# Spreading the rotary rotation of the attention layer's query tiles over several attention steps on the Vector engine

A Trainium2 kernel in raw Bass, reviewed for correctness before it was run.

## The reference

~~~python
import jax, jax.numpy as jnp
from jax import lax
import numpy as np
D_MODEL = 1024
BATCH = 1
SEQ = 1024
DEPTH = 4
DEC_BATCH = 8
DEC_SEQ = 1
PAST_LEN = 1024
PAGE_SIZE = 128
N_MIXERS = 3
N_LAYERS_A = (DEPTH + 2) // 3
N_LAYERS_B = (DEPTH + 1) // 3
N_LAYERS_C = DEPTH // 3
NORM_EPS = 1e-6
LN_EPS = 1e-5
A_EXPAND = 2
D_A = A_EXPAND * D_MODEL
CHUNK = 128
A_GROUPS = 4
HEAD_DIM = 64
N_HEADS = D_MODEL // HEAD_DIM
N_KV_HEADS = N_HEADS // 8
Q_PER_KV = N_HEADS // N_KV_HEADS
WINDOW = 128
ROPE_THETA = 10000.0
D_RNN = D_MODEL
C_BLOCKS = 4
C_BLOCK_W = D_RNN // C_BLOCKS
CONV_W = 4
LRU_C = 8.0
kernel_name = 'hybrid_gmlp_swa_rglru_decode_step'
def rms_norm(x, g):
    xf = x.astype(jnp.float32)
    y = xf * lax.rsqrt(jnp.mean(xf * xf, axis=-1, keepdims=True) + NORM_EPS)
    return (y * g.astype(jnp.float32)).astype(x.dtype)
def layer_norm(x, g, b):
    xf = x.astype(jnp.float32)
    mu = jnp.mean(xf, axis=-1, keepdims=True)
    var = jnp.mean(jnp.square(xf - mu), axis=-1, keepdims=True)
    y = (xf - mu) * lax.rsqrt(var + LN_EPS)
    return (y * g.astype(jnp.float32) + b.astype(jnp.float32)).astype(x.dtype)
def rope(x, pos):
    half = HEAD_DIM // 2
    inv_freq = ROPE_THETA ** (-jnp.arange(half, dtype=jnp.float32) / half)
    ang = pos.astype(jnp.float32)[:, None] * inv_freq[None, :]
    cos = jnp.cos(ang)[:, None, :]
    sin = jnp.sin(ang)[:, None, :]
    xf = x.astype(jnp.float32)
    x1, x2 = xf[..., :half], xf[..., half:]
    return jnp.concatenate([x1 * cos - x2 * sin, x2 * cos + x1 * sin], axis=-1).astype(x.dtype)
def sink_softmax(scores, mask, sinks):
    s = jnp.where(mask, scores.astype(jnp.float32), -jnp.inf)
    sink = sinks.astype(jnp.float32)[..., None, None]
    m = jnp.maximum(jnp.max(s, axis=-1, keepdims=True), sink)
    e = jnp.exp(s - m)
    return e / (jnp.sum(e, axis=-1, keepdims=True) + jnp.exp(sink - m))
def mixer_a(h, w_in, ln_g, ln_b, w_s, b_s, w_out):
    bsz, t_len, _ = h.shape
    u, v, g = jnp.split(h @ w_in, 3, axis=-1)
    u = jax.nn.gelu(u)
    v = layer_norm(jax.nn.gelu(v), ln_g, ln_b)
    n_chunks = -(-t_len // CHUNK)
    pad = n_chunks * CHUNK - t_len
    vc = jnp.pad(v, ((0, 0), (0, pad), (0, 0))).reshape(bsz, n_chunks, CHUNK, A_GROUPS, D_A // A_GROUPS)
    causal = jnp.tril(jnp.ones((CHUNK, CHUNK), dtype=bool))
    ws = jnp.where(causal[None], w_s, 0.0)
    mixed = jnp.einsum('gts,bnsgc->bntgc', ws, vc) + b_s.T[None, None, :, :, None]
    mixed = mixed.reshape(bsz, n_chunks * CHUNK, D_A)[:, :t_len]
    out = (u * mixed * jax.nn.silu(g)) @ w_out
    return out, v
def project_b(h, w_in):
    bsz, t_len, _ = h.shape
    qd, kd = N_HEADS * HEAD_DIM, N_KV_HEADS * HEAD_DIM
    z = h @ w_in
    q = z[..., :qd].reshape(bsz, t_len, N_HEADS, HEAD_DIM)
    k = z[..., qd:qd + kd].reshape(bsz, t_len, N_KV_HEADS, HEAD_DIM)
    v = z[..., qd + kd:qd + 2 * kd].reshape(bsz, t_len, N_KV_HEADS, HEAD_DIM)
    g = z[..., qd + 2 * kd:]
    return q, k, v, g
def mixer_b_prompt(h, w_in, sinks, w_out):
    bsz, t_len, _ = h.shape
    q, k, v, g = project_b(h, w_in)
    pos = jnp.arange(t_len, dtype=jnp.int32)
    q, k = rope(q, pos), rope(k, pos)
    nb = t_len // WINDOW
    qb = q.reshape(bsz, nb, WINDOW, N_KV_HEADS, Q_PER_KV, HEAD_DIM)
    kb = k.reshape(bsz, nb, WINDOW, N_KV_HEADS, HEAD_DIM)
    vb = v.reshape(bsz, nb, WINDOW, N_KV_HEADS, HEAD_DIM)
    prev = lambda a: jnp.pad(a, ((0, 0), (1, 0), (0, 0), (0, 0), (0, 0)))[:, :-1]
    kk = jnp.concatenate([prev(kb), kb], axis=2)
    vv = jnp.concatenate([prev(vb), vb], axis=2)
    scores = jnp.einsum('bnqkgd,bnskd->bnkgqs', qb, kk) * (HEAD_DIM ** -0.5)
    blk = jnp.arange(nb)[:, None, None]
    qpos = blk * WINDOW + jnp.arange(WINDOW)[None, :, None]
    kpos = (blk - 1) * WINDOW + jnp.arange(2 * WINDOW)[None, None, :]
    mask = (kpos <= qpos) & (qpos - kpos <= WINDOW) & (kpos >= 0)
    p = sink_softmax(scores, mask[None, :, None, None], sinks.reshape(N_KV_HEADS, Q_PER_KV))
    o = jnp.einsum('bnkgqs,bnskd->bnqkgd', p.astype(vv.dtype), vv).reshape(bsz, t_len, N_HEADS * HEAD_DIM)
    out = (o * jax.nn.silu(g)) @ w_out
    keep = min(WINDOW, t_len)
    return out, k[:, t_len - keep:], v[:, t_len - keep:]
def mixer_b_sample(h, buf_k, buf_v, w_in, sinks, w_out):
    bsz, t_len, _ = h.shape
    wb = buf_k.shape[1]
    q, k, v, g = project_b(h, w_in)
    qpos = PAST_LEN + jnp.arange(t_len, dtype=jnp.int32)
    q, k = rope(q, qpos), rope(k, qpos)
    kk = jnp.concatenate([buf_k.astype(k.dtype), k], axis=1)
    vv = jnp.concatenate([buf_v.astype(v.dtype), v], axis=1)
    kpos = jnp.concatenate([PAST_LEN - wb + jnp.arange(wb, dtype=jnp.int32), qpos])
    qg = q.reshape(bsz, t_len, N_KV_HEADS, Q_PER_KV, HEAD_DIM)
    scores = jnp.einsum('btkgd,bskd->bkgts', qg, kk) * (HEAD_DIM ** -0.5)
    mask = (kpos[None, :] <= qpos[:, None]) & (qpos[:, None] - kpos[None, :] <= WINDOW)
    p = sink_softmax(scores, mask, sinks.reshape(N_KV_HEADS, Q_PER_KV))
    o = jnp.einsum('bkgts,bskd->btkgd', p.astype(vv.dtype), vv).reshape(bsz, t_len, N_HEADS * HEAD_DIM)
    out = (o * jax.nn.silu(g)) @ w_out
    keep = min(WINDOW, wb + t_len)
    return out, kk[:, wb + t_len - keep:], vv[:, wb + t_len - keep:]
def mixer_c(h, conv_buf, h0, pos, w_in, conv_w, conv_b, w_a, b_a, w_x, b_x, lam, w_out):
    bsz, t_len, _ = h.shape
    xr, g = jnp.split(h @ w_in, 2, axis=-1)
    xpad = jnp.concatenate([conv_buf.astype(xr.dtype), xr], axis=1)
    xc = conv_b + xpad[:, 0:t_len] * conv_w[0]
    for tap in range(1, CONV_W):
        xc = xc + xpad[:, tap:tap + t_len] * conv_w[tap]
    new_conv = xpad[:, t_len:]
    xblk = xc.reshape(bsz, t_len, C_BLOCKS, C_BLOCK_W)
    r = jax.nn.sigmoid(jnp.einsum('btnc,ncd->btnd', xblk, w_a).reshape(bsz, t_len, D_RNN) + b_a)
    i_gate = jax.nn.sigmoid(jnp.einsum('btnc,ncd->btnd', xblk, w_x).reshape(bsz, t_len, D_RNN) + b_x)
    log_a = -LRU_C * r.astype(jnp.float32) * jax.nn.softplus(-lam.astype(jnp.float32))
    a = jnp.exp(log_a)
    mult = jnp.sqrt(-jnp.expm1(2.0 * log_a))
    mult = jnp.where((pos == 0)[None, :, None], 1.0, mult)
    bterm = mult * (i_gate * xc).astype(jnp.float32)
    bterm = bterm.at[:, 0].add(a[:, 0] * h0.astype(jnp.float32))
    def combine(left, right):
        a1, b1 = left
        a2, b2 = right
        return a1 * a2, a2 * b1 + b2
    _, hs = lax.associative_scan(combine, (a, bterm), axis=1)
    out = (hs.astype(h.dtype) * jax.nn.silu(g)) @ w_out
    return out, new_conv, hs[:, -1]
def setup_inputs(seed: int = 0) -> dict:
    key = jax.random.key(seed)
    ks = jax.random.split(key, 32)
    f32 = jnp.float32
    def nrm(k, shape, scale):
        return jax.random.normal(k, shape, f32) * scale
    w_buf = min(WINDOW, PAST_LEN)
    qkvg = 2 * N_HEADS * HEAD_DIM + 2 * N_KV_HEADS * HEAD_DIM
    u = jax.random.uniform(ks[29], (N_LAYERS_C, D_RNN), f32, 0.9, 0.999)
    base = u ** (1.0 / LRU_C)
    c_lam = jnp.log(base) - jnp.log1p(-base)
    return {
        'x_prompt': nrm(ks[0], (BATCH, SEQ, D_MODEL), 1.0),
        'x_sample': nrm(ks[1], (DEC_BATCH, DEC_SEQ, D_MODEL), 1.0),
        'cache_b_k': nrm(ks[2], (N_LAYERS_B, DEC_BATCH, w_buf, N_KV_HEADS, HEAD_DIM), 1.0),
        'cache_b_v': nrm(ks[3], (N_LAYERS_B, DEC_BATCH, w_buf, N_KV_HEADS, HEAD_DIM), 1.0),
        'state_c_conv': nrm(ks[4], (N_LAYERS_C, DEC_BATCH, CONV_W - 1, D_RNN), 1.0),
        'state_c_h': nrm(ks[5], (N_LAYERS_C, DEC_BATCH, D_RNN), 0.5),
        'norm_pre': 1.0 + nrm(ks[6], (DEPTH, D_MODEL), 0.02),
        'norm_post': 1.0 + nrm(ks[7], (DEPTH, D_MODEL), 0.02),
        'a_w_in': nrm(ks[8], (N_LAYERS_A, D_MODEL, 3 * D_A), D_MODEL ** -0.5),
        'a_ln_g': 1.0 + nrm(ks[9], (N_LAYERS_A, D_A), 0.02),
        'a_ln_b': nrm(ks[10], (N_LAYERS_A, D_A), 0.02),
        'a_w_s': nrm(ks[11], (N_LAYERS_A, A_GROUPS, CHUNK, CHUNK), CHUNK ** -0.5),
        'a_b_s': 1.0 + nrm(ks[12], (N_LAYERS_A, A_GROUPS, CHUNK), 0.02),
        'a_w_out': nrm(ks[13], (N_LAYERS_A, D_A, D_MODEL), D_A ** -0.5),
        'b_w_in': nrm(ks[14], (N_LAYERS_B, D_MODEL, qkvg), D_MODEL ** -0.5),
        'b_sinks': nrm(ks[15], (N_LAYERS_B, N_HEADS), 1.0),
        'b_w_out': nrm(ks[16], (N_LAYERS_B, N_HEADS * HEAD_DIM, D_MODEL), (N_HEADS * HEAD_DIM) ** -0.5),
        'c_w_in': nrm(ks[17], (N_LAYERS_C, D_MODEL, 2 * D_RNN), D_MODEL ** -0.5),
        'c_conv_w': nrm(ks[18], (N_LAYERS_C, CONV_W, D_RNN), CONV_W ** -0.5),
        'c_conv_b': nrm(ks[19], (N_LAYERS_C, D_RNN), 0.02),
        'c_w_a': nrm(ks[20], (N_LAYERS_C, C_BLOCKS, C_BLOCK_W, C_BLOCK_W), C_BLOCK_W ** -0.5),
        'c_b_a': nrm(ks[21], (N_LAYERS_C, D_RNN), 0.02),
        'c_w_x': nrm(ks[22], (N_LAYERS_C, C_BLOCKS, C_BLOCK_W, C_BLOCK_W), C_BLOCK_W ** -0.5),
        'c_b_x': nrm(ks[23], (N_LAYERS_C, D_RNN), 0.02),
        'c_lam': c_lam,
        'c_w_out': nrm(ks[24], (N_LAYERS_C, D_RNN, D_MODEL), D_RNN ** -0.5),
    }
def reference(x_prompt, x_sample, cache_b_k, cache_b_v, state_c_conv, state_c_h,
              norm_pre, norm_post,
              a_w_in, a_ln_g, a_ln_b, a_w_s, a_b_s, a_w_out,
              b_w_in, b_sinks, b_w_out,
              c_w_in, c_conv_w, c_conv_b, c_w_a, c_b_a, c_w_x, c_b_x, c_lam, c_w_out):
    xp, xs = x_prompt, x_sample
    pos_p = jnp.arange(xp.shape[1], dtype=jnp.int32)
    pos_s = PAST_LEN + jnp.arange(xs.shape[1], dtype=jnp.int32)
    a_v_s = []
    b_kp, b_vp, b_ks, b_vs = [], [], [], []
    c_cp, c_hp, c_cs, c_hs = [], [], [], []
    for i in range(DEPTH):
        kind, j = i % N_MIXERS, i // N_MIXERS
        hp = rms_norm(xp, norm_pre[i])
        hs = rms_norm(xs, norm_pre[i])
        if kind == 0:
            yp, _ = mixer_a(hp, a_w_in[j], a_ln_g[j], a_ln_b[j], a_w_s[j], a_b_s[j], a_w_out[j])
            ys, vs = mixer_a(hs, a_w_in[j], a_ln_g[j], a_ln_b[j], a_w_s[j], a_b_s[j], a_w_out[j])
            a_v_s.append(vs)
        elif kind == 1:
            yp, kp, vp = mixer_b_prompt(hp, b_w_in[j], b_sinks[j], b_w_out[j])
            ys, ks_, vs_ = mixer_b_sample(hs, cache_b_k[j], cache_b_v[j], b_w_in[j], b_sinks[j], b_w_out[j])
            b_kp.append(kp); b_vp.append(vp); b_ks.append(ks_); b_vs.append(vs_)
        else:
            yp, cp, hlp = mixer_c(hp, jnp.zeros((hp.shape[0], CONV_W - 1, D_RNN), hp.dtype),
                                  jnp.zeros((hp.shape[0], D_RNN), jnp.float32), pos_p,
                                  c_w_in[j], c_conv_w[j], c_conv_b[j], c_w_a[j], c_b_a[j],
                                  c_w_x[j], c_b_x[j], c_lam[j], c_w_out[j])
            ys, cs, hls = mixer_c(hs, state_c_conv[j], state_c_h[j], pos_s,
                                  c_w_in[j], c_conv_w[j], c_conv_b[j], c_w_a[j], c_b_a[j],
                                  c_w_x[j], c_b_x[j], c_lam[j], c_w_out[j])
            c_cp.append(cp); c_hp.append(hlp); c_cs.append(cs); c_hs.append(hls)
        xp = xp + rms_norm(yp, norm_post[i])
        xs = xs + rms_norm(ys, norm_post[i])
    new_a_v_sample = jnp.stack(a_v_s)
    new_b_k_prompt = jnp.stack(b_kp)
    new_b_v_prompt = jnp.stack(b_vp)
    new_b_k_sample = jnp.stack(b_ks)
    new_b_v_sample = jnp.stack(b_vs)
    new_c_conv_prompt = jnp.stack(c_cp)
    new_c_h_prompt = jnp.stack(c_hp)
    new_c_conv_sample = jnp.stack(c_cs)
    new_c_h_sample = jnp.stack(c_hs)
    return (xp, xs, new_a_v_sample, new_b_k_prompt, new_b_v_prompt, new_b_k_sample, new_b_v_sample,
            new_c_conv_prompt, new_c_h_prompt, new_c_conv_sample, new_c_h_sample)
_drawn_inputs = setup_inputs
def setup_inputs(seed=0):
    import zlib
    import numpy as np
    out = dict(_drawn_inputs(seed))
    spreads = {}
    factors = {'a_ln_g': 2.811,
     'a_ln_b': 2.839,
     'a_b_s': 3.085,
     'b_sinks': 3.856,
     'c_b_a': 8.0,
     'c_b_x': 7.028}
    for name, (base, spread) in spreads.items():
        noise = np.random.default_rng([zlib.crc32(name.encode()), seed]).standard_normal(out[name].shape)
        drawn = base * np.exp(spread * noise) if base else spread * noise
        out[name] = __import__('jax').numpy.asarray(drawn.astype(out[name].dtype))
    for name, factor in factors.items():
        out[name] = (out[name] * factor).astype(out[name].dtype)
    return out
~~~

## The kernel before

This version passed the check below.

Parts that the change does not touch are left out, as marked.

~~~python
from contextlib import ExitStack
import numpy as np
import concourse.bass as bass
from concourse import mybir
F32 = mybir.dt.float32
F32R = mybir.dt.float32r
ALU = mybir.AluOpType
ACT = mybir.ActivationFunctionType
AX = mybir.AxisListType
P = 128
D = 1024
KT = D // P
T = 1024
NS = 8
NT = T + NS
CH = 3
CW = NT // CH
TILE = NT * 4
DA = 2048
MA = DA // P
NH, HD, NKV = 16, 64, 2
WIN = 128
NBLK = T // WIN
CONV = 4
NEG = -1e30
W_RING = 3
SCALE = HD ** -0.5
A_EARLY = 3
LAST = KT - 3
TRIPLE = ((0, 0), (1, 0), (2, 0), (0, 1), (0, 2), (1, 1), (2, 1), (1, 2), (2, 2))
SQ_RING = 15
X_PARTS = (4, 2, 2)
N_UNITS = (3 * MA + 2 * KT) * 2 + (2 * KT + 2 + KT) + (2 * KT + 4 + KT)
# ... lines 34 to 47 left out
PER_LAYER = {
# ... lines 49 to 58 left out
def build(nc, io):
    with ExitStack() as ctx:
        def sem(name):
            return ctx.enter_context(nc.semaphore(name))
        base = (nc.sbuf_base + 31) // 32 * 32
        W_AT = base
        X_AT = W_AT + 3 * 2 * 4096
        R_AT = [X_AT + KT * TILE, X_AT + KT * TILE + MA * TILE]
        S_AT = R_AT[1] + MA * TILE
        END = nc.sbuf_usable_end
# ... lines 69 to 107 left out
        ps = ctx.enter_context(nc.psum_tensor("ps", [P, 8, 512], F32))
# ... lines 109 to 125 left out
        for i, kind in enumerate("abca"):
            L = Layer()
            L.i, L.kind, L.j = i, kind, i // 3
            hreg = [0, 1, 0, 1][i]
            H_AT, O_AT = R_AT[hreg], R_AT[1 - hreg]
# ... lines 131 to 173 left out
            if kind == "b":
# ... lines 175 to 186 left out
                rope_at = o
                L.cos = at(n + "cos", o, [P, NT]); o += TILE
                L.sin = at(n + "sin", o, [P, NT]); o += TILE
                L.sw = at(n + "sw", o, [P, NT]); o += TILE
                L.mask = at(n + "mask", o, [P, 2, 2 * WIN]); o += 4 * WIN * 4
                L.v8 = at(n + "v8", o, [P, P]); o += 512
# ... lines 193 to 211 left out
                L.ss = at(n + "ss", rope_at + 2 * TILE + NS * 32 * 4, [P, 2, WIN + 1])
                L.Rq, L.rope_in, L.sw_done, L.k_rot, L.vf_done, L.v_tr = s("Rq"), s("rope_in"), s("sw_done"), s("k_rot"), s("vf_done"), s("v_tr")
                L.vtok_done, L.kout, L.at_in, L.kset, L.rotated = s("vtok_done"), s("kout"), s("at_in"), s("kset"), s("rotated")
                L.S, L.B, L.X, L.C, L.TP, L.PC = s("S"), s("B"), s("X"), s("C"), s("TP"), s("PC")
                L.PV, L.Dy, L.Hh, L.Lo, L.zs, L.ssS, L.ssE = s("PV"), s("Dy"), s("Hh"), s("Lo"), s("zs"), s("ssS"), s("ssE")
# ... lines 217 to 297 left out
        STEPS = 4 * NBLK
        LATE = 30
        HALF = KT // 2
        STEP_PIECES = {0: ((2, 0, KT),), 1: ((3, 0, HALF),), 2: ((3, HALF, KT), (4, 0, KT)),
# ... lines 302 to 322 left out
        def _(sp):
# ... lines 324 to 349 left out
            def layer_loads(L):
# ... lines 351 to 357 left out
                if L.kind == "b":
                    sp.dma_start(L.sin[:], io["sin"]).then_inc(L.rope_in.sem, 16)
                    sp.dma_start(L.cos[:], io["cos"]).then_inc(L.rope_in.sem, 16)
                    sp.dma_start(L.mask[:], io["mask"]).then_inc(L.at_in.sem, 16)
                    sp.dma_start(L.sink[:], io["sink"].partition_broadcast(P).rearrange("p o h -> p (o h)")).then_inc(L.at_in.sem, 16)
# ... lines 363 to 371 left out
            def q_swap(L, j, m):
                sp.wait_ge(*L.in_done.at(j + 1))
                sp.wait_ge(*L.rotated.at(m))
                for a in range(4):
                    b = a ^ 1
                    sp.dma_start(L.sw[32 * a:32 * a + 32, :], L.q[32 * b:32 * b + 32, m, :]).then_inc(L.sw_done.sem, 16)
            u = 2
            for L, prev in zip(layers, [None] + layers):
                while u < L.u1:
# ... lines 381 to 413 left out
                    if L.kind == "b" and u == L.u0 + 18:
                        sp.wait_ge(*L.rotated.at(KT))
                        sp.dma_start(L.kc[:, :, 0:WIN], io["kcb"]).then_inc(L.at_in.sem, 16)
                        sp.dma_start(L.vc[:], io["vct"].rearrange("b s f -> s b f")).then_inc(L.at_in.sem, 16)
# ... lines 418 to 434 left out
        def _(pool):
# ... lines 436 to 444 left out
            LA, LB, LC, LZ = layers
# ... lines 446 to 449 left out
        def _(pe):
            def product(slot, w, hi, lo, ready=None, free=None, between=None):
                for k in range(KT):
                    if ready is not None:
                        pe.wait_ge(*ready(k))
                    for t, (wt, mv) in enumerate(((w_hi, hi), (w_hi, lo), (w_lo, hi))):
                        for ch in range(CH):
                            mm = nc.tensor.matmul(ps[:, 3 * slot + ch, 0:CW], wt[:, w, k, :],
                                                  mv[:, k, ch * CW:(ch + 1) * CW],
                                                  start=(k == 0 and t == 0), stop=(k == KT - 1 and t == 2))
                    if free is not None:
# ... lines 461 to 464 left out
            def unit(w, slot, u, r, hi, lo, ready=None, free=None, between=None):
# ... lines 466 to 471 left out
                else:
                    mm.then_inc(result, 3)
            def piece_of(slot, u, ch, hi, lo):
                for k in range(KT):
                    for t, (wt, mv) in enumerate(((w_hi, hi), (w_hi, lo), (w_lo, hi))):
                        mm = nc.tensor.matmul(ps[:, 3 * slot + ch, 0:CW], wt[:, u % W_RING, k, :], mv[:, k, part(ch)],
                                              start=(k == 0 and t == 0), stop=(k == KT - 1 and t == 2))
                return mm
            def unit_by_parts(u, r, hi, lo, spread=None):
                pe.wait_ge(w_lo_done, u + 1)
                for ch in range(CH):
                    if spread is not None and ch == 1:
                        spread(2)
                    pe.wait_ge(evac[r % 2], 3 * (r // 2) - 2 + ch)
                    piece_of(r % 2, u, ch, hi, lo).then_inc(result, 1)
            def units(n, u, r, hi, lo, ready=None):
                for j in range(n):
# ... lines 489 to 640 left out
            def layer_b(L):
# ... lines 642 to 652 left out
                def piece(p, first=0, end=KT):
                    w, ch = u + piece_unit(p), piece_part(p)
                    if ch == 0 and first == 0:
                        pe.wait_ge(w_lo_done, w + 1)
                    if first == 0:
# ... lines 658 to 661 left out
                    for k in range(first, end):
                        for t, (wt, mv) in enumerate(((w_hi, L.h_hi), (w_hi, L.h_lo), (w_lo, L.h_hi))):
                            mm = nc.tensor.matmul(ps[:, p % 2, 0:CW], wt[:, w % W_RING, k, :], mv[:, k, part(ch)],
                                                  start=(k == 0 and t == 0), stop=(k == KT - 1 and t == 2))
                    if end == KT:
                        mm.then_inc(result, 1)
                def scores(i):
                    qd, n = divmod(i, NBLK)
                    if n == 0:
                        pe.wait_ge(*L.rotated.at(2 * qd + 2))
                    if i == 0:
                        pe.wait_ge(*L.kset.at(1))
# ... lines 674 to 696 left out
                def values(i):
# ... lines 698 to 710 left out
                    mm.then_inc(L.PV.sem, 1)
                def out_part(j, ch, ks):
                    w, slot = u + 18 + j, j % 2
                    for k in ks:
                        for t, (wt, mv) in enumerate(((w_hi, L.y_hi), (w_hi, L.y_lo), (w_lo, L.y_hi))):
                            mm = nc.tensor.matmul(ps[:, 3 * slot + ch, 0:CW], wt[:, w % W_RING, k, :], mv[:, k, ch * CW:(ch + 1) * CW],
                                                  start=(k == 0 and t == 0), stop=(k == KT - 1 and t == 2))
                    return mm
# ... lines 719 to 790 left out
            def layer_c(L):
# ... lines 792 to 797 left out
                def gate_unit(n):
# ... lines 799 to 802 left out
                    for q in range(4):
                        slot = (first + q) % 2
                        pe.wait_ge(evac[slot], 3 * ((first + q) // 2))
                        for i in range(2):
                            for t, (wt, mv) in enumerate(((w_hi, L.xc_hi[:, i]), (w_hi, L.xc_lo[i]), (w_lo, L.xc_hi[:, i]))):
                                for ch in range(CH):
                                    mm = nc.tensor.matmul(ps[:, 3 * slot + ch, 0:CW], wt[:, u_ % W_RING, 2 * q + i, :],
                                                          mv[:, ch * CW:(ch + 1) * CW],
                                                          start=(i == 0 and t == 0), stop=(i == 1 and t == 2))
                        mm.then_inc(result, 3)
# ... lines 813 to 829 left out
        def _(act):
# ... lines 831 to 1040 left out
            def layer_b(L):
                def swap(src):
                    for a in range(4):
                        b = a ^ 1
                        rows, other = slice(32 * a, 32 * a + 32), slice(32 * b, 32 * b + 32)
                        act.dma_start(L.sw[rows, :], src(other)).then_inc(L.sw_done.sem, 16)
                act.wait_ge(*L.in_done.at(1))
                swap(lambda rows: L.kf[rows, :])
                def q_swap(j, m):
                    act.wait_ge(*L.in_done.at(j + 1))
                    act.wait_ge(*L.rotated.at(m))
                    swap(lambda rows: L.q[rows, m, :])
                def silu(j, m):
# ... lines 1054 to 1073 left out
                def gate_tanh(p):
                    act.wait_ge(*L.piece_read.at(p + 1))
                    if p == LATE + 1:
                        act.wait_ge(*L.rotated.at(KT))
                    if p >= LATE + 2:
                        act.wait_ge(*L.gate_done.at(p - LATE - 1))
# ... lines 1080 to 1204 left out
        def _(dve):
            V = nc.vector
# ... lines 1207 to 1216 left out
            def cross(prev, L):
                def out_add(j, c):
                    if prev.kind == "a":
                        slot = triple_slot(j)
                        dve.wait_ge(result, triple_done(prev, j, c))
                        acc = prev.acc[:, LAST + j, part(c)]
                        V.tensor_tensor(acc, ps[:, 3 * slot + c, 0:CW], acc, ALU.add)
                        V.drain().then_inc(evac[slot], 1)
                        V.drain().then_inc(prev.acc_done.sem, 1)
                def out_sum(j, c):
                    dve.wait_ge(*squared(prev, j, c))
                    V.tensor_tensor(ssq[:, part(c)], ssq[:, part(c)], sq_own[:, :], ALU.add).then_inc(prev.yssq_done.sem, 1)
                    V.drain()
                def low(c, k):
# ... lines 1231 to 1234 left out
                def tiles(c, ks):
                    for k in ks:
                        if prev is not None:
# ... lines 1238 to 1247 left out
                            V.scalar_tensor_tensor(x[:, k, part(c)], prev.acc[:, k, part(c)], g_post[:, prev.i, k:k + 1],
                                                   x[:, k, part(c)], ALU.mult, ALU.add).then_inc(prev.x_new.sem, 1)
                            if L is not None and k == 0:
                                V.drain()
# ... lines 1252 to 1310 left out
            def add_up(total, part, first):
                if first:
                    V.tensor_copy(total[:], part)
                else:
                    V.tensor_tensor(total[:], total[:], part, ALU.add)
            def read(out, slot, r):
                dve.wait_ge(result, 3 * r)
                V.tensor_tensor(chunks(out), psum_result(slot), chunks(rx[:]), ALU.mult)
                V.drain().then_inc(evac[slot], 3)
            def decay_constants(L):
                dve.wait_ge(*L.sp_e.at(1))
                V.tensor_scalar(L.sp[:, 2], L.sp[:, 0], 2.0, None, ALU.add)
                V.drain()
                V.reciprocal(L.sp[:, 2], L.sp[:, 2])
# ... lines 1325 to 1330 left out
                for d in (15, 13, 11, 9, 7, 5, 3, 1):
                    V.tensor_tensor(L.sp[:, 4], L.sp[:, 4], L.sp[:, 3], ALU.mult)
                    V.drain()
                    V.tensor_scalar(L.sp[:, 4], L.sp[:, 4], 1.0 / d, None, ALU.add)
                    V.drain()
                V.tensor_tensor(L.sp[:, 4], L.sp[:, 4], L.sp[:, 2], ALU.mult)
# ... lines 1337 to 1339 left out
                V.drain()
                V.scalar_tensor_tensor(L.sp[:, 1], L.sp[:, 5], 8.0, L.sp[:, 4], ALU.mult, ALU.add)
                V.drain()
                V.tensor_scalar(L.sp[:, 2], L.sp[:, 1], -1.0, None, ALU.mult)
# ... lines 1344 to 1352 left out
            def layer_a(L):
# ... lines 1354 to 1389 left out
                def normal(m):
# ... lines 1391 to 1393 left out
                    V.drain()
                    V.tensor_scalar(L.vstage[:], L.vstage[:], col_of(ln_g, L.j, m), col_of(ln_b, L.j, m), ALU.mult, ALU.add)
                    V.drain().then_inc(L.vst.sem, 1)
                    V.tensor_copy(tile_of(v_new, m), L.vstage[:, T:NT])
                def mixed(m, g):
                    yt = tile_of(L.y, m)
                    dve.wait_ge(*L.mix.at(m + 1))
                    V.tensor_tensor(yt[:, 0:T].rearrange("p (a b) -> p a b", b=P),
                                    ps[:, 6:8, :].rearrange("p a (b n) -> p (a b) n", n=P),
                                    bs_bc[:, g:g + 1, :].to_broadcast([P, NBLK, P]), ALU.add)
                    V.tensor_scalar(yt[:, T:NT], L.vstage[:, T:NT], corner[:, g:g + 1], bs_bc[:, g, 0:1], ALU.mult, ALU.add)
                    V.drain()
                    V.tensor_tensor(yt, yt, L.ug[:], ALU.mult)
                    V.drain().then_inc(L.y_done.sem, 1)
                def out_low(first, end):
                    for m in range(first, end):
                        w_low(L.u0 + 3 * MA + m + 2)
                read_u(0)
                for c in range(CH):
                    dve.wait_ge(*L.stat.at(2 * c + 2))
                    V.tensor_tensor(L.vstage[:, part(c)], L.mu[:, part(c)], L.mu[:, part(c)], ALU.mult)
                    V.drain()
                    V.tensor_tensor(L.rstd[:, part(c)], L.rstd[:, part(c)], L.vstage[:, part(c)], ALU.subtract)
                    V.drain()
                    V.tensor_scalar(L.rstd[:, part(c)], L.rstd[:, part(c)], 0.0, None, ALU.max).then_inc(L.var_done.sem, 1)
                read_g(0)
                w_low(L.u0 + MA + 3)
                dve.wait_ge(*L.rstd_done.at(CH))
                def low_part(m):
                    dve.wait_ge(*L.y_high.at(m + 1))
                    early = KT <= m < KT + A_EARLY
                    V.tensor_tensor(L.y_lo[:, m, :], L.y[:, m, :], L.y_hi_x[:, m - KT, :] if early else L.y_hi[:, m % KT, :],
                                    ALU.subtract).then_inc(L.y_low.sem, 1)
                def body(m, g):
                    normal(m - 1)
                    if m == 1:
                        gated(0)
                    read_u(m)
                    if m == MA - 1:
                        for n in range(6):
                            low_part(n)
                    read_g(m)
                    mixed(m - 1, g)
                    w_low(L.u0 + MA + 2 * m + 3)
                    gated(m)
                body(1, 0)
                for g in range(4):
                    for m in range(max(2, 4 * g + 1), min(MA, 4 * g + 5)):
                        body(m, g)
                low_part(6)
                low_part(7)
                normal(MA - 1)
                out_low(0, 2)
                mixed(MA - 1, 3)
                out_low(2, 5)
                for m in range(KT, KT + A_EARLY):
                    low_part(m)
                out_low(5, KT - 1)
                low_part(KT + A_EARLY)
                out_low(KT - 1, KT)
                for m in range(KT + A_EARLY + 1, 2 * KT):
                    low_part(m)
                r += 2 * MA + KT
                for m in range(LAST):
                    w_low(L.u1 - KT + m + 2)
                    dve.wait_ge(result, 3 * (r + m + 1))
                    V.tensor_tensor(chunks(L.acc[:, m, :]), psum_result(m % 2), chunks(L.acc[:, m, :]), ALU.add)
                    V.drain().then_inc(evac[m % 2], 3)
                    V.drain().then_inc(L.acc_done.sem, 1)
                    dve.wait_ge(*L.ysq_done.at(m + 1))
                    add_up(ssq, sqt[:], m == 0)
                    V.drain().then_inc(L.yssq_done.sem, 1)
            def layer_b(L):
                r = L.r0
                V.drain().then_inc(L.in_done.sem, 1)
                V.drain().then_inc(L.in_done.sem, 1)
                V.drain().then_inc(L.vf_done.sem, 1)
                def rotate(t, n):
                    dve.wait_ge(*L.sw_done.at(n))
                    V.tensor_tensor(L.sw[:], L.sw[:], L.sin[:], ALU.mult)
                    V.tensor_tensor(t, t, L.cos[:], ALU.mult)
                    V.drain()
                    V.tensor_tensor(t, t, L.sw[:], ALU.add)
                    V.drain()
                def rotate_q(m):
                    rotate(L.q[:, m, :], 64 * m + 128)
                    V.drain().then_inc(L.rotated.sem, 1)
                def read_q(m):
                    read(L.q[:, m, :], m, r + 3 + m)
                    V.drain().then_inc(L.in_done.sem, 1)
                read_q(0)
                w_low(L.u0 + 4)
                dve.wait_ge(*L.rope_in.at(16 * 2))
                V.memset(L.kd[:, :, 0:P], 0.0)
                V.memset(L.vtok[:, 0, :], 0.0)
                rotate(L.kf[:], 64)
                V.drain().then_inc(L.k_rot.sem, 1)
                read_q(1)
                dve.wait_ge(*L.v_tr.at(1))
                V.tensor_copy(L.vtok[:, 1:NBLK + 1, :], ps[:, 6:8, :].rearrange("p a (b n) -> p (a b) n", n=P))
                V.drain().then_inc(L.vtok_done.sem, 1)
                w_low(L.u0 + 5)
                rotate_q(0)
                rotate_q(1)
                read(L.gate[:, 0, :], 0, r + 5)
                V.drain().then_inc(L.in_done.sem, 1)
                w_low(L.u0 + 6)
                dve.wait_ge(*L.v_tr.at(2))
                V.tensor_copy(L.v8[0:NS, :], ps[0:NS, 6, 0:P])
                V.drain().then_inc(L.vtok_done.sem, 1)
                read(L.gate[:, 1, :], 1, r + 6)
                V.drain().then_inc(L.in_done.sem, 1)
                w_low(L.u0 + 7)
                def cols(n):
                    return slice(n * WIN, (n + 1) * WIN)
                def read_piece(p):
                    j, ch = piece_unit(p), piece_part(p)
                    is_q, m = piece_tile(p)
                    dve.wait_ge(result, 3 * (r + 6) + p + 1)
                    if p >= LATE:
                        if ch == 0:
                            dve.wait_ge(*L.kout.at(16 * 6))
                        V.scalar_tensor_tensor(L.gate[:, m, part(ch)], ps[:, p % 2, 0:CW], 0.5, rx[:, part(ch)], ALU.mult, ALU.mult
                                               ).then_inc(L.piece_read.sem, 1)
                    else:
                        V.tensor_tensor((L.q if is_q else L.gate)[:, m, part(ch)], ps[:, p % 2, 0:CW], rx[:, part(ch)], ALU.mult
                                        ).then_inc(L.piece_read.sem, 1)
                    if ch == 2:
                        V.drain().then_inc(L.in_done.sem, 1)
                        V.drain().then_inc(evac[j % 2], 3)
                def gate_silu(p):
                    dve.wait_ge(*L.gate_th.at(p - LATE + 1))
                    g = L.gate[:, 6 + p % 2, part(piece_part(p))]
                    V.scalar_tensor_tensor(g, L.th[p % 2][:], 1.0, g, ALU.add, ALU.mult).then_inc(L.gate_done.sem, 1)
                    V.drain()
                def maxima(i):
                    qd, n = divmod(i, NBLK)
                    p = i % 2
                    dve.wait_ge(*L.S.at(i + 1))
                    if i >= 2:
                        dve.wait_ge(*L.TP.at(i - 1))
                    for h in range(4):
                        half, t = divmod(h, 2)
                        V.tensor_tensor_reduce(L.sc[:, p, h, :], ps[:, 2 + half, t * 2 * WIN:(t + 1) * 2 * WIN],
                                               L.mask[:, min(n, 1), :], SCALE, L.sink[:, 4 * qd + h:4 * qd + h + 1],
                                               ALU.add, ALU.max, L.mx[:, p, 0, h:h + 1])
                    V.drain()
                    V.tensor_scalar(L.mx[:, p, 1, :], L.mx[:, p, 0, :], -1.0, None, ALU.mult)
                    V.tensor_tensor(L.mx[:, p, 3, :], L.sink[:, 4 * qd:4 * qd + 4], L.mx[:, p, 0, :], ALU.subtract)
                    V.drain().then_inc(L.B.sem, 1)
                def sums(i):
                    p = i % 2
                    dve.wait_ge(*L.X.at(i + 1))
                    V.tensor_tensor(L.rq[:, p], L.mx[:, p, 2, :], L.mx[:, p, 3, :], ALU.add)
                    V.drain()
                    V.reciprocal(L.rq[:, p], L.rq[:, p]).then_inc(L.Rq.sem, 1)
                def outputs(i):
                    qd, n = divmod(i, NBLK)
                    dve.wait_ge(*L.PV.at(i + 1))
                    if n == 0 and qd < 3:
                        dve.wait_ge(*L.act_done.at(2 * qd + 2))
                    g = L.gate[:, 2 * qd:2 * qd + 2, cols(n)]
                    V.tensor_tensor(g, ps[:, 6, (i % 2) * 2 * WIN:(i % 2 + 1) * 2 * WIN].rearrange("p (t n) -> p t n", t=2), g, ALU.mult
                                    ).then_inc(L.Dy.sem, 1)
                def lows(i):
                    qd, n = divmod(i, NBLK)
                    dve.wait_ge(*L.Hh.at(i + 1))
                    V.tensor_tensor(L.y_lo[:, 2 * qd:2 * qd + 2, cols(n)], L.gate[:, 2 * qd:2 * qd + 2, cols(n)],
                                    L.y_hi[:, 2 * qd:2 * qd + 2, cols(n)], ALU.subtract).then_inc(L.Lo.sem, 1)
                W1 = WIN + 1
                def sample_keys():
                    V.memset(L.qz[:], 0.0)
                    V.drain()
                    for kv in range(2):
                        for half in range(2):
                            V.tensor_copy(L.qz[HD * kv:HD * kv + HD, :, 8 * kv + half:8 * kv + 8:2],
                                          L.q[HD * half:HD * half + HD, 4 * kv:4 * kv + 4, T:NT].rearrange("p t b -> p b t"))
                    dve.wait_ge(*L.at_in.at(16 * 7))
                    for kv in range(2):
                        rows = slice(HD * kv, HD * kv + HD)
                        V.tensor_copy(L.kc[rows, :, WIN], L.kd[rows, kv, P + T:P + NT])
                    V.drain().then_inc(L.zs.sem, 1)
                def sample_maxima():
                    dve.wait_ge(*L.ssS.at(1))
                    V.tensor_scalar(L.ss[:], ps[:, 7, 0:2 * W1].rearrange("p (j n) -> p j n", j=2), SCALE, None, ALU.mult)
                    V.drain()
                    V.tensor_reduce(L.sm[:, 0], L.ss[:], AX.X, ALU.max)
                    V.drain()
                    V.tensor_tensor(L.sm[:, 0], L.sm[:, 0], L.sk[:], ALU.max)
                    V.drain()
                    V.tensor_tensor(L.ss[:], L.ss[:], L.sm[:, 0].rearrange("p (e o) -> p e o", o=1).to_broadcast([P, 2, W1]),
                                    ALU.subtract)
                    V.tensor_tensor(L.sm[:, 2], L.sk[:], L.sm[:, 0], ALU.subtract)
                    V.drain().then_inc(L.ssE.sem, 1)
                def sample_normals():
                    dve.wait_ge(*L.ssX.at(1))
                    V.tensor_reduce(L.sm[:, 1], L.ss[:], AX.X, ALU.add)
                    V.drain()
                    V.tensor_tensor(L.sm[:, 1], L.sm[:, 1], L.sm[:, 2], ALU.add)
                    V.drain()
                    V.reciprocal(L.sm[:, 3], L.sm[:, 1])
                    V.drain()
                    V.tensor_tensor(L.ss[:], L.ss[:], L.sm[:, 3].rearrange("p (e o) -> p e o", o=1).to_broadcast([P, 2, W1]),
                                    ALU.mult)
                    V.drain()
                    V.tensor_tensor(L.last[:].rearrange("p (j g) -> p j g", j=2),
                                    L.ss[:, :, WIN:W1].to_broadcast([P, 2, 4]),
                                    L.sel[:, NH:NH + 4].rearrange("p (o g) -> p o g", o=1).to_broadcast([P, 2, 4]), ALU.mult)
                    V.drain().then_inc(L.ssN.sem, 1)
                def sample_probs():
                    dve.wait_ge(*L.ssT.at(1))
                    V.tensor_copy(L.pts[:].rearrange("p j n -> p (j n)"), ps[:, 7, 0:2 * P])
                    V.tensor_tensor(L.zo[0:NS], ps[0:NS, 7, 2 * P:2 * P + NH].rearrange("p (o h) -> p o h", o=1).to_broadcast([NS, NS, NH]),
                                    L.dx[0:NS], ALU.mult)
                    V.drain().then_inc(L.ssP.sem, 1)
                def sample_outputs():
                    dve.wait_ge(*L.ssO.at(1))
                    o = 2 * P + NH
                    for kv in range(2):
                        src = ps[HD * kv:HD * kv + HD, 7, o:o + P].rearrange("p (b k t r) -> p k r t b", b=NS, k=2, t=4)
                        for half in range(2):
                            rows = slice(HD * half, HD * half + HD)
                            V.tensor_tensor(L.ys[rows, 4 * kv:4 * kv + 4, :], src[:, kv, half], L.gate[rows, 4 * kv:4 * kv + 4, T:NT],
                                            ALU.mult)
                    V.drain().then_inc(L.ssY.sem, 1)
                read_piece(0)
                dve.wait_ge(*L.at_in.at(16 * 5))
                maxima(0)
                to_rotate = []
                for i in range(STEPS):
                    if i + 1 < STEPS:
                        maxima(i + 1)
                    sums(i)
                    now = step_pieces(i) if i else ((1, 0, KT),) + step_pieces(0)
                    for p in pieces_ended(now[:1]):
                        read_piece(p)
                    if i:
                        outputs(i - 1)
                    if i >= 2:
                        lows(i - 2)
                    for p in pieces_ended(now[1:]):
                        read_piece(p)
                    for p in late_end(i - 1) if i else ():
                        gate_silu(p)
                    if i == 22:
                        w_low(L.u0 + 18)
                    if i == 30:
                        w_low(L.u0 + 19)
                    for j in units_ended(i - 1) if i else []:
                        w_low(L.u0 + j + 2)
                        is_q, m = piece_tile(3 * (j - 6))
                        if is_q:
                            rotate_q(m)
                    if i == 23:
                        sample_keys()
                    if i == 25:
                        sample_maxima()
                    if i == 26:
                        sample_normals()
                    if i == 28:
                        sample_probs()
                    if i == 30:
                        sample_outputs()
                lows(STEPS - 2)
                outputs(STEPS - 1)
                dve.wait_ge(*L.ssH.at(1))
                V.tensor_tensor(L.y_lo[:, :, T:NT], L.ys[:], L.y_hi[:, :, T:NT], ALU.subtract).then_inc(L.y_lo_done.sem, 1)
                lows(STEPS - 1)
                yssq(L)
            def layer_c(L):
                r = L.r0
                for j in range(2):
                    V.memset(L.xr[j][:, 0:CONV - 1], 0.0)
                V.drain()
                dve.wait_ge(*L.c_in.at(32))
                def tap(t, m):
                    return col_of(cvec, t, m)
                def read_x(m):
                    read(L.xr[m % 2][:, CONV - 1:CONV - 1 + NT], m % 2, m + (r + 1))
                    w_low(L.u0 + 2 + m)
                def conv(m):
                    xr = L.xr[m % 2]
                    st = L.st[:, m]
                    V.tensor_copy(st[:, CONV - 1, :], xr[:, CONV - 1 + T:CONV - 1 + NT])
                    V.tensor_copy(tile_of(L.cp, m), xr[:, T:T + CONV - 1])
                    out = tile_of(L.xc, m)
                    V.tensor_scalar(out[:, 0:T], xr[:, 0:T], tap(0, m), tap(4, m), ALU.mult, ALU.add)
                    V.tensor_scalar(out[:, T:NT], st[:, 0, :], tap(0, m), tap(4, m), ALU.mult, ALU.add)
                    V.drain()
                    for t in range(1, CONV):
                        V.scalar_tensor_tensor(out[:, 0:T], xr[:, t:t + T], tap(t, m), out[:, 0:T], ALU.mult, ALU.add)
                        V.scalar_tensor_tensor(out[:, T:NT], st[:, t, :], tap(t, m), out[:, T:NT], ALU.mult, ALU.add)
                        V.drain()
                    V.drain().then_inc(L.conv_done.sem, 1)
                def decay(m):
                    rt, rc = L.rt[:, m % 2, :], L.rc[m % 2]
                    dve.wait_ge(*L.th.at(m + 1))
                    V.tensor_tensor(L.hs[:], rt, rt, ALU.mult)
                    V.drain()
                    V.scalar_tensor_tensor(rc[:], L.hs[:], 1.0, rc[:], ALU.add, ALU.mult)
                    V.drain().then_inc(L.pm.sem, 1)
                def recur(m):
                    rt, it, rc = L.rt[:, m % 2, :], L.it[:, m % 2, :], L.rc[m % 2]
                    dve.wait_ge(*L.root2.at(m + 1))
                    V.memset(rc[:, 0:1], 1.0)
                    V.drain()
                    dve.wait_ge(*L.ix.at(m + 1))
                    V.tensor_tensor(it, it, rc[:], ALU.mult)
                    V.tensor_tensor(L.hs[:, T:NT], rt[:, T:NT], L.h0[:, m, :], ALU.mult)
                    V.drain()
                    V.tensor_tensor_scan(L.hs[:, 0:T], rt[:, 0:T], it[:, 0:T], 0.0, ALU.mult, ALU.add)
                    V.tensor_tensor(L.hs[:, T:NT], L.hs[:, T:NT], it[:, T:NT], ALU.add)
                    V.drain().then_inc(L.used.sem, 1)
                    V.tensor_copy(L.hp[:, m:m + 1], L.hs[:, T - 1:T])
                    V.tensor_copy(L.hn[:, m, :], L.hs[:, T:NT])
                def gated(m):
                    dve.wait_ge(*L.g_act.at(m + 1))
                    V.tensor_tensor(L.it[:, m % 2, :], L.hs[:], L.gate[:, m, :], ALU.mult)
                    V.drain().then_inc(L.y_done.sem, 1)
                def low(m):
                    dve.wait_ge(*L.y_hi_done.at(m + 1))
                    V.tensor_tensor(L.y_lo[:, m, :], L.it[:, m % 2, :], L.y_hi[:, m, :], ALU.subtract)
                    V.drain().then_inc(L.y_lo_done.sem, 1)
                def conv_low(n):
                    for t in range(2):
                        dve.wait_ge(*L.xh.at(2 * n + t + 1))
                        V.tensor_tensor(L.xc_lo[t][:], L.xc[:, 2 * n + t, :], L.xc_hi[:, t, :], ALU.subtract
                                        ).then_inc(L.xsplit.sem, 1)
                def read_g(m):
                    read(L.gate[:, m, :], m % 2, L.g_result(m) + 1)
                    V.drain().then_inc(L.in_done.sem, 1)
                for m in range(KT):
                    conv(m)
# ... lines 1727 to 1759 left out
INS = {
    "xt": (KT, P, NT), "wu": (N_UNITS, P, 8 * P), "ident": (P, P), "tri": (P, P),
    "g_pre": (P, 4, KT), "g_post": (P, 4, KT), "ln_g": (P, 2, MA), "ln_b": (P, 2, MA), "cvec": (P, 8, KT),
    "wst": (2, P, 4, P), "bs": (2, 4, P), "corner": (2, 4),
    "cos": (P, NT), "sin": (P, NT), "sink": (1, NH), "sink_s": (P, 2), "sel": (P, NH + 4), "mask": (P, 2, 2 * WIN), "dx": (NS, NS, NH),
    "kct": (P, WIN, NS), "kcb": (P, NS, WIN), "vct": (NS, WIN, P),
    "st": (P, KT, CONV - 1, NS), "h0": (P, KT, NS),
}
OUTS = {
# ... lines 1769 to 1771 left out
def shape_constants():
# ... lines 1773 to 1781 left out
    return {
        "ident": np.eye(P, dtype=np.float32),
        "tri": (row[:, None] <= row[None, :]).astype(np.float32),
        "cos": np.cos(angle), "sin": np.sin(angle) * sign,
        "mask": mask.astype(np.float32),
        "dx": np.repeat(np.eye(NS, dtype=np.float32)[:, :, None], NH, axis=2),
# ... lines 1788 to 1794 left out
def lay_out(i):
# ... lines 1796 to 1817 left out
    sink_s = np.tile(np.concatenate([sinks, np.zeros(NH, np.float32)])[:, None], (4, 2))
# ... lines 1819 to 1832 left out
def kernel(**inputs):
# ... lines 1834 to 1838 left out
    for name, shape in INS.items():
        arrays["in_" + name] = np.ascontiguousarray(laid[name])
        assert arrays["in_" + name].shape == shape, (name, arrays["in_" + name].shape, shape)
        io[name] = nc.dram_tensor("in_" + name, shape, F32, kind="ExternalInput").ap()
    for name, shape in OUTS.items():
        io[name] = nc.dram_tensor("out_" + name, shape, F32, kind="ExternalOutput").ap()
    io["x_save"] = nc.dram_tensor("x_save", (KT, P, NT), F32, kind="Internal").ap()
# ... lines 1846 to 1865 left out
~~~

## The change

In the attention layer, the Vector engine rotated each later query tile in one block of full-width operations inside a single attention step, which made that step long. The change splits the rotation by column third with `rotate_part(m, ch)` and queues three parts per tile in `to_rotate`. One part runs per step, so the work is spread evenly between maxima, sums and piece reads. The low half of the first output weight unit moves from step 22 to step 24 to stay clear of the last rotations.

~~~diff
--- before.py
+++ after.py
@@ -1477,8 +1477,19 @@
                     V.drain()
                 def rotate_q(m):
                     rotate(L.q[:, m, :], 64 * m + 128)
                     V.drain().then_inc(L.rotated.sem, 1)
+                def rotate_part(m, ch):
+                    if ch == 0:
+                        dve.wait_ge(*L.sw_done.at(64 * m + 128))
+                    t, sw = L.q[:, m, part(ch)], L.sw[:, part(ch)]
+                    V.tensor_tensor(sw, sw, L.sin[:, part(ch)], ALU.mult)
+                    V.tensor_tensor(t, t, L.cos[:, part(ch)], ALU.mult)
+                    V.drain()
+                    V.tensor_tensor(t, t, sw, ALU.add)
+                    V.drain()
+                    if ch == CH - 1:
+                        V.drain().then_inc(L.rotated.sem, 1)
                 def read_q(m):
                     read(L.q[:, m, :], m, r + 3 + m)
                     V.drain().then_inc(L.in_done.sem, 1)
                 read_q(0)
@@ -1632,19 +1643,21 @@
                     if i >= 2:
                         lows(i - 2)
                     for p in pieces_ended(now[1:]):
                         read_piece(p)
+                    if to_rotate:
+                        rotate_part(*to_rotate.pop(0))
                     for p in late_end(i - 1) if i else ():
                         gate_silu(p)
-                    if i == 22:
+                    if i == 24:
                         w_low(L.u0 + 18)
                     if i == 30:
                         w_low(L.u0 + 19)
                     for j in units_ended(i - 1) if i else []:
                         w_low(L.u0 + j + 2)
                         is_q, m = piece_tile(3 * (j - 6))
                         if is_q:
-                            rotate_q(m)
+                            to_rotate += [(m, ch) for ch in range(CH)]
                     if i == 23:
                         sample_keys()
                     if i == 25:
                         sample_maxima()
~~~

## The check

The check is the build for the chip, then a run in the instruction-level simulator with its race detector on. The run must end, and the outputs must be finite and agree with the reference within bounds. The ways it can end:

A. it passes
B. a data race: two accesses to the same memory (SBUF, PSUM or DRAM) that nothing orders, a PSUM bank conflict among them
C. a semaphore race: a wait that different increments can meet, or an increment or clear that is not ordered with a wait and can change what the wait sees
D. deadlock or hang: instructions wait on each other for ever, whether the build finds the cycle, the simulator stops, or the run times out
E. NaN or inf turns up in an output or on the way
F. wrong values: finite, but they differ from the reference by more than the check allows
G. a read of memory that was never written or still holds another tile's data, or an access out of bounds
H. the build refuses the kernel: no space, an operand or instruction that the hardware rules do not allow, or a check of the builder such as low-precision accumulation
I. the chip stops the program with an error

## The review, before the run

**Arithmetic and memory of the split.** `rotate_part` does the same products as `rotate` on columns `part(ch)`. The three parts are disjoint in `L.q`, `L.sw`, `L.cos` and `L.sin`. A `V.drain()` separates the two products from the sum, and another follows the sum. Values are unchanged.

**`sw` reuse.** Only `ch == 0` waits on `sw_done` at `64 * m + 128`, and that count covers all four row swaps over full width. The next swap waits on `rotated.at(m)`. `rotated` is raised only at `ch == CH - 1`, after the drains, so the single `sw` tile is not overwritten early. No race is visible here.

**Increment count.** `rotated` still rises once per tile, eight in all. The counts match; what has to be checked is when each increment comes.

**When the increment comes (least trusted).** `rotated` gates the PE. At `n == 0`, `scores(i)` does `pe.wait_ge(*L.rotated.at(2 * qd + 2))`. With `NBLK` = 8, `scores(8)` needs `rotated` at 4, so q2 and q3 must both be finished. The Vector engine asks for that result one step ahead. Step 7 opens with `maxima(8)`, which waits on `L.S.at(9)`, that is, on `scores(8)`. So the fourth increment must be issued by the end of Vector step 6.

Tracing the queue from the visible schedule:
- Piece 2 ends in step 0 (`0: ((2, 0, KT),)`), which closes unit 6 (q2). `units_ended(0)` is read at i = 1, and the append comes after that trip's pop. The q2 parts run at i = 2, 3 and 4, so `rotated` is 3 at step 4.
- Unit 7 (q3) owns pieces 3 to 5. Step 1 does half of piece 3, and step 2 does `((3, HALF, KT), (4, 0, KT))`. Piece 5 therefore ends in step 3 at the earliest.
- `units_ended(3)` is read at i = 4, again after the pop. The q3 parts run at i = 5, 6 and 7 at best.
- The part with `ch == 2`, the only one that raises `rotated`, sits in step 7 behind `maxima(8)`.

The cycle is: the Vector engine in `maxima(8)` waits for `S`, the PE in `scores(8)` waits for `rotated` 4, and that increment is later in the Vector engine's own in-order stream. The Trainium skill's PSUM page says the Vector queue is strict FIFO, so nothing overtakes the wait. Before the change `rotate_q(3)` ran whole at i = 4 or shortly after, which met the deadline of step 6. The split adds three steps of latency, and the diff leaves `STEP_PIECES` untouched.

The piece order is in omitted lines, but it can hardly rescue this. `piece_tile(3 * (j - 6))` gives three pieces per unit. Any order that places q3 after q2 ends it no earlier than piece 5.

**A second way to stick.** The swap for q3 waits on `rotated.at(3)`, now raised at step 4 instead of step 1. If the ACT stream issues that swap before the exponentials `sums(4)` waits for, it stalls sooner. Those lines are not shown.

**Later deadlines of the same kind.** q5 is due before `maxima(16)` in step 15, and q7 before `maxima(24)` in step 23. `sample_keys` at i = 23 waits for `at_in` 7, whose loads wait for `rotated.at(KT)`. It also clears `qz`, which appears to lie over `sw`. These need the last part by step 22.

**`w_low(L.u0 + 18)` at 24.** It stays after unit 17 and before unit 19 at step 30, so the order holds. It also falls after the `rotated.at(KT)` wait that SP makes at unit `u0 + 18`. Whether the PE needs this unit earlier cannot be seen.

**Shapes, space, dtypes.** There are no new tiles, all operands are SBUF fp32, and the slices are of legal width.

Chances: A 4%, B 1%, C 1%, D 91%, E 0.5%, F 1%, G 0.5%, H 0.5%, I 0.5%.

Forecast: D.

## The result

The version deadlocked.

~~~text
DeadlockException: Deadlock detected!
simulate(): machine quiescent with 17 timeline(s) still parked — deadlock:
  core 0 I-17544: parked on SemWait { wait: SyncWait { sync_type: semaphore, id: 179, ant_name: Some("TP"), wait_mode: sem_ge_imm, wait_value: Some(7), wait_reg: None }, receive_overhead_ns: 4 }
  core 0 I-20184: parked on SemWait { wait: SyncWait { sync_type: semaphore, id: 175, ant_name: Some("S"), wait_mode: sem_ge_imm, wait_value: Some(9), wait_reg: None }, receive_overhead_ns: 11 }
  core 0 I-379: parked on SemWait { wait: SyncWait { sync_type: semaphore, id: 108, ant_name: Some("result"), wait_mode: sem_ge_imm, wait_value: Some(222), wait_reg: None }, receive_overhead_ns: 0 }
  core 0 I-702: parked on SemWait { wait: SyncWait { sync_type: semaphore, id: 164, ant_name: Some("Rq"), wait_mode: sem_ge_imm, wait_value: Some(8), wait_reg: None }, receive_overhead_ns: 35 }
  core 0 I-704: parked on DeviceAcquire { device: Engine { engine: Pool, component: WAIT_STAGE }, role: OTHER, parts: DeviceParts { mask: 65535, mode: 0 } }
  core 0 I-706: parked on DeviceAcquire { device: Engine { engine: Pool, component: WAIT_STAGE }, role: OTHER, parts: DeviceParts { mask: 65535, mode: 0 } }
  core 0 I-708: parked on DeviceAcquire { device: Engine { engine: Pool, component: WAIT_STAGE }, role: OTHER, parts: DeviceParts { mask: 65535, mode: 0 } }
  core 0 I-710: parked on DeviceAcquire { device: Engine { engine: Pool, component: WAIT_STAGE }, role: OTHER, parts: DeviceParts { mask: 65535, mode: 0 } }
  core 0 I-712: parked on DeviceAcquire { device: Engine { engine: Pool, component: WAIT_STAGE }, role: OTHER, parts: DeviceParts { mask: 65535, mode: 0 } }
  core 0 I-7147: parked on SemWait { wait: SyncWait { sync_type: semaphore, id: 174, ant_name: Some("rotated"), wait_mode: sem_ge_imm, wait_value: Some(4), wait_reg: None }, receive_overhead_ns: 12 }
  core 0 I-714: parked on DeviceAcquire { device: Engine { engine: Pool, component: WAIT_STAGE }, role: OTHER, parts: DeviceParts { mask: 65535, mode: 0 } }
  core 0 I-716: parked on DeviceAcquire { device: Engine { engine: Pool, component: WAIT_STAGE }, role: OTHER, parts: DeviceParts { mask: 65535, mode: 0 } }
  core 0 I-718: parked on DeviceAcquire { device: Engine { engine: Pool, component: WAIT_STAGE }, role: OTHER, parts: DeviceParts { mask: 65535, mode: 0 } }
  core 0 I-726: parked on DeviceAcquire { device: Engine { engine: Pool, component: ISSUE_QUEUE }, role: OTHER, parts: DeviceParts { mask: 65535, mode: 0 } }
  Core 0: PE waits 
~~~

## The repair

A later version passed the same check. Against the failing version:

~~~diff
--- before.py
+++ after.py
@@ -1638,31 +1638,33 @@
                     now = step_pieces(i) if i else ((1, 0, KT),) + step_pieces(0)
                     for p in pieces_ended(now[:1]):
                         read_piece(p)
                     if i:
                         outputs(i - 1)
                     if i >= 2:
                         lows(i - 2)
                     for p in pieces_ended(now[1:]):
                         read_piece(p)
-                    if to_rotate:
-                        rotate_part(*to_rotate.pop(0))
+                    for j in units_ended(i - 1) if i else []:
+                        is_q, m = piece_tile(3 * (j - 6))
+                        if is_q:
+                            to_rotate += [(m, ch) for ch in range(CH)]
+                    for m, ch in to_rotate[:2]:
+                        rotate_part(m, ch)
+                    to_rotate = to_rotate[2:]
                     for p in late_end(i - 1) if i else ():
                         gate_silu(p)
                     if i == 24:
                         w_low(L.u0 + 18)
                     if i == 30:
                         w_low(L.u0 + 19)
                     for j in units_ended(i - 1) if i else []:
                         w_low(L.u0 + j + 2)
-                        is_q, m = piece_tile(3 * (j - 6))
-                        if is_q:
-                            to_rotate += [(m, ch) for ch in range(CH)]
                     if i == 23:
                         sample_keys()
                     if i == 25:
                         sample_maxima()
                     if i == 26:
                         sample_normals()
                     if i == 28:
                         sample_probs()
                     if i == 30:
~~~

## Which parts matter

Each of these was run through the same check:

- only the part of the repair at lines 1647 to 1648 (from `if to_rotate:`) of the failing version: failed with a data race ("RaceCondition: Single-core race (core 0) / READ(l1_sw_102) without proper synchronization with prior op WRITE(l1_sw_102) that updates sw_done to 272, but this READ only waited on sw_done >= 256. The prior op is SDMA packets on HWDGE queue of SP (qSPDynamicHW) engines 0,1,2,3,4,5,6,7,8,9,10,11,12,13,14,15 (#118 on engine 0). / Prior Instruction I-372 :  SP DMACopy wait:S[rotated]>=3 out=[dt.float32@l1_sw_102_set:[[1032, 32], [1, 1032]]] in=[dt.float32@l1_q_91_set+267288:[[8256, 32], [1, 1032]]] queue=qSPDynamicHW mode=Copy oob_is_err=True cce_op=AluOpType")
- only the part of the repair at lines 1657 to 1659 (from `is_q, m = piece_tile(3 * (j - 6))`) of the failing version: deadlocked, as before

## Why

**The fault.** The increment of `rotated` for query tile 3 stands in the Vector engine's stream behind a wait that needs it. Two features of the change put it there: one part per step (`rotate_part(*to_rotate.pop(0))`), and a queue filled only after that trip's pop (`to_rotate += [(m, ch) for ch in range(CH)]`).

**The waits in code order.**
- Vector engine, trip i = 7: `maxima(i + 1)` is `maxima(8)`. It opens the trip and waits on `L.S.at(i + 1)`, which is `S` at 9. The pop comes later in the same trip.
- PE: `scores(8)` has qd = 1 and n = 0. It begins with `pe.wait_ge(*L.rotated.at(2 * qd + 2))`, which is `rotated` at 4. Only after that can it give the ninth `S`.

**The count.**
- q0 and q1 are rotated before the loop, so `rotated` is 2.
- q2's unit ends in step 0 and is queued at the end of trip 1. Its parts run in trips 2, 3 and 4, so `rotated` becomes 3 in trip 4.
- The printed steps 1 and 2 reach only piece 4, so the next unit ends in step 3 at the earliest. It is queued at the end of trip 4, and its parts run in trips 5, 6 and 7 at best.
- Only `ch == CH - 1` raises `rotated`, so the fourth increment falls in trip 7 or later, behind `maxima(8)`.

The tool prints both halves of the cycle: a wait on `S` for 9 and a wait on `rotated` for 4. The wait on `Rq` for 8 follows from it, because `sums(7)` comes after `maxima(8)`. The parked `TP` wait for 7 fits a PE stopped at `scores(8)`.

**The repair.** It has two parts, and the run of each alone shows that both are needed.
- The part at `if to_rotate:` fills the queue before the parts are taken and takes two per trip. If q3's unit ends in step 3, its parts run two in trip 4 and one in trip 5. `rotated` then reaches 4 before trip 7, and a unit ending in step 4 would still finish in trip 6. The increment now precedes the wait in the same stream, so the cycle is removed and not merely hidden.
- The part at `is_q, m = piece_tile(3 * (j - 6))` deletes the old fill.

With the first part alone, each tile is queued twice. The race report fits that: q2 waits for `64 * m + 128` = 256, and 272 is the first row swap of the next tile, released by `wait:S[rotated]>=3`. A second rotation of q2 therefore reads `sw` with nothing that orders it against q3's swap, which writes the same tile. This failure comes from the double fill; it does not show the new pace to be wrong.

With the second part alone, nothing fills the queue and `rotated` stays at 2, which fits the deadlock reported.

The move of `w_low(L.u0 + 18)` to 24 has nothing to do with the fault, since the repair keeps it.

**Not settled.** By the same count, for a unit ending in step 3, either half of the new scheme would meet this deadline. Filling first at one part per trip ends in trip 6, and so does filling last at two per trip. Neither was run, and the later deadlines depend on lines left out. The step in which q3's unit really ends is not printed. The place of the `result` wait for 222 in the chain is not shown either.

## On a chip

The chip would hang too: the PE waits for `rotated`, and the Vector engine waits for `S` ahead of the instruction that raises `rotated`. This rests on the code order, on the Trainium skill's page "PSUM — Partial Sum Buffer", which calls the Vector queue strict FIFO, and on its page "Debugging Trainium Hangs", which names unsatisfiable semaphore waits as a cause of hangs. No chip run is shown.

## The review in hindsight

The review forecast D and named the cycle that the tool printed: `S` at 9 against `rotated` at 4. The deciding step was to turn `scores(8)` into a deadline, "the fourth increment must be issued by the end of Vector step 6", and then to count pops from the printed `STEP_PIECES`. It also noticed that the append comes after the pop, which costs each tile a trip and which the repair changes.

Two side remarks need a note. The second way to stick supposed that the ACT stream might issue q3's swap. The later race report shows the write that takes `sw_done` to 272 on the SP queue, and it played no part in the failure. The review also set trip 22 as the deadline for both `maxima(24)` and `sample_keys`. That holds for the pair, because `maxima(24)` opens trip 23. For `sample_keys` taken alone, trip 23 would do, since the pop precedes it in that trip.

## What to carry to other kernels

When one block of work is spread over several loop trips, find every wait in other engines on the semaphore it raises, and turn each into the last trip in which the increment may come. Then count the new trip of the final part, including the trip lost when the queue is filled after it is popped. An increment that falls behind its own engine's wait on the consumer is a deadlock even when the total counts agree. When a queue's fill is moved, delete the old fill: with both in place here, the run ended in a data race.
